# A change to a kernel

A Trainium2 kernel in Tile. Each change is traced through the code before it is run; then its result is given, and at the end why.

## The inputs

From the reference program:

~~~python
D_MODEL = 1024
BATCH = 1
SEQ = 512
DEPTH = 1
ROPE_THETA = 500000.0
EPS = 1e-6
Q_BLOCK = 128
NEG = -1e30
MLA_HEADS = 8
MLA_NOPE = 64
MLA_ROPE = 32
MLA_QK = MLA_NOPE + MLA_ROPE
MLA_V = 64
MLA_Q_LORA = 768
MLA_KV_LORA = 256
NSA_HEADS = 8
NSA_KV_GROUPS = 2
NSA_REP = NSA_HEADS // NSA_KV_GROUPS
NSA_HEAD = 64
NSA_ROT = NSA_HEAD // 4
CMP_LEN = 32
CMP_STRIDE = 16
CMP_HIDDEN = 256
SEL_LEN = 64
SEL_TOP = 8
SEL_Q_BLOCK = 64
WINDOW = 256
N_NSA_BRANCH = 3
FORCE_BONUS = 1e4
KV_W = NSA_KV_GROUPS * NSA_HEAD
N_BRANCH = 2
D_FF = -(-8 * D_MODEL // (3 * 256)) * 256
N_MOD = 6
IN_SIZES = (MLA_Q_LORA, MLA_KV_LORA, MLA_ROPE, NSA_HEADS * NSA_HEAD,
            KV_W, KV_W, KV_W, KV_W, KV_W, KV_W,
            NSA_HEADS * N_NSA_BRANCH, D_MODEL, D_MODEL)
D_IN = sum(IN_SIZES)
kernel_name = "hybrid_mla_nsa_adaln_block"
~~~

The reference program's inputs, by name, type and shape:

~~~text
x: float32 [1, 512, 1024]
c: float32 [1, 1024]
positions: int32 [1, 512]
ada_w: float32 [1, 1024, 6144]
ada_b: float32 [1, 6144]
norm1_gain: float32 [1, 1024]
w_in: float32 [1, 1024, 4408]
mla_q_a_gain: float32 [1, 768]
mla_w_q_b: float32 [1, 768, 768]
mla_kv_a_gain: float32 [1, 256]
mla_w_kv_b: float32 [1, 256, 1024]
mla_q_gain: float32 [1, 96]
mla_k_gain: float32 [1, 96]
nsa_q_gain: float32 [1, 64]
nsa_kc_gain: float32 [1, 64]
nsa_ks_gain: float32 [1, 64]
nsa_kw_gain: float32 [1, 64]
cmp_pos_k: float32 [1, 32, 64]
cmp_w1_k: float32 [1, 2048, 256]
cmp_w2_k: float32 [1, 256, 64]
cmp_pos_v: float32 [1, 32, 64]
cmp_w1_v: float32 [1, 2048, 256]
cmp_w2_v: float32 [1, 256, 64]
w_o_mla: float32 [1, 512, 1024]
w_o_nsa: float32 [1, 512, 1024]
w_out: float32 [1, 1024, 1024]
norm2_gain: float32 [1, 1024]
ffn_w_gate: float32 [1, 1024, 2816]
ffn_w_up: float32 [1, 1024, 2816]
ffn_w_down: float32 [1, 2816, 1024]
~~~

## The kernel

This version passes the check below. Parts that the changes do not touch are left out, as marked.

~~~python
from contextlib import ExitStack, nullcontext
import numpy as np
import concourse.bass as bass
import concourse.tile as tile
from concourse import mybir
from concourse._compat import with_exitstack
from concourse.masks import make_identity
F32 = mybir.dt.float32
F32R = mybir.dt.float32r
I32 = mybir.dt.int32
BF16 = mybir.dt.bfloat16
AF = mybir.ActivationFunctionType
ALU = mybir.AluOpType
AX = mybir.AxisListType
PSUM = bass.MemoryType.PSUM
DRAM = bass.MemoryType.DRAM
P = 128
S = 512
NT = S // P
D = 1024
KD = D // P
# ... lines 22 to 41 left out
Y_MODS = 6
# ... lines 43 to 51 left out
SEG_C = 2360
# ... lines 53 to 84 left out
        for _ in range(count - 1):
# ... lines 86 to 101 left out
def hybrid_block(ctx, tc, a, out, taps=None, stop=None):
    nc = tc.nc
    act, dve, pool, sp = nc.scalar, nc.vector, nc.gpsimd, nc.sync
# ... lines 105 to 118 left out
        def matmul(self, *args, **kw):
            self.note(nc.tensor.matmul(*args, **kw).ins)
        def transpose(self, *args, **kw):
            self.note(nc.tensor.transpose(*args, **kw).ins)
    pe = Paced()
    def tap(name, ap, dst=None):
        if taps is not None and name in taps:
            d = taps[name] if dst is None else dst(taps[name])
            sp.dma_start(out=d, in_=ap)
    def f32v(ap):
        return ap.bitcast(F32)
    def hi_of(dst, src, scale=1.0):
        act.activation(out=dst, in_=src, func=AF.Copy, scale=scale)
    def lo_of(dst, src, hi, eng=None):
        (eng or dve).tensor_tensor(out=dst, in0=src, in1=f32v(hi), op=ALU.subtract)
    def scope():
        return ctx.enter_context(ExitStack())
    cst = ctx.enter_context(tc.tile_pool(name="cst", bufs=1))
    wp = ctx.enter_context(tc.tile_pool(name="wp", bufs=4))
    mm = ctx.enter_context(tc.tile_pool(name="mm", bufs=4, space=PSUM))
    sc = ctx.enter_context(tc.tile_pool(name="sc", bufs=2, space=PSUM))
    tp = ctx.enter_context(tc.tile_pool(name="tp", bufs=2, space=PSUM))
    dr = ctx.enter_context(tc.tile_pool(name="dr", bufs=1, space=DRAM))
    ident = cst.tile([P, P], F32, name="ident")
# ... lines 143 to 149 left out
    hpool = hp.enter_context(tc.tile_pool(name="hpool", bufs=1))
    sp0 = s0.enter_context(tc.tile_pool(name="sp0", bufs=1, reuse_waits="tile"))
# ... lines 152 to 163 left out
        sp.dma_start(out=xt, in_=a["x"][0, t * P : (t + 1) * P, :])
        x_sb.append(xt)
    pt = tp.tile([P, S], F32, name="pt", tag="tp")
# ... lines 167 to 169 left out
    cols = cst.tile([P, 56], F32, name="cols")
    pt = tp.tile([P, S], F32, name="pt", tag="tp")
    pe.transpose(pt[:, :56], vec, ident[:56, :56])
    dve.tensor_copy(out=cols, in_=pt[:, :56])
    def rsqrt(dst, src, pool_, tag):
        n = src.shape[-1]
        rows = src.shape[0]
# ... lines 177 to 211 left out
    def wchunk(src, parts, n, eng_lo=None):
        raw = wp.tile([P, 1024], F32, name="raw", tag="raw")
        rv = raw[:, : parts * n].rearrange("p (a n) -> p a n", a=parts)
        sp.dma_start(out=rv, in_=src)
# ... lines 216 to 221 left out
    def rows(w, r0, parts, c0, n):
        return w[r0 : r0 + parts * P, c0 : c0 + n].rearrange("(a p) n -> p a n", p=P)
# ... lines 224 to 228 left out
    def turn_psum(nm):
        turn_at[0] += 1
        if turn_at[0] % 2:
            return tp.tile([P, 4, P], F32, name=nm, tag="tp")
        return sc.tile([P, 4, P], F32, name=nm, tag="sc")
    def run(gen):
        for _ in gen:
            pass
    def in_order(on):
        return tc.manual_schedule(engines={mybir.EngineType.PE}) if on else nullcontext()
    def steps(gen, n):
        for _ in range(n):
            if next(gen, "end") == "end":
                break
# ... lines 243 to 248 left out
    def weave(main, side, n=1, every=1):
        for i, _ in enumerate(main):
            if i % every == every - 1:
                steps(side, n)
    def mix(*pairs):
        todo = [[g, n, 0] for g, n in pairs if n]
        while todo:
            best = min(todo, key=lambda e: (e[2] + 0.5) / e[1])
            if next(best[0], "end") == "end":
                todo.remove(best)
            else:
                best[2] += 1
                yield
    class Side:
        def __init__(self):
            self.jobs = []
        def start(self, total, *quotas):
            self.total, self.at = total, 0
            self.jobs = [[g, q, 0] for g, q in quotas]
        def tick(self):
            self.at += 1
            for job in self.jobs:
                due = job[1] * self.at // self.total
# ... lines 272 to 274 left out
    def with_side(gen):
        for _ in gen:
            side.tick()
    def gemm_tok(A, w, kt, c0, n, consume, tag="", eng_lo=None):
        ps = [mm.tile([P, S], F32, name=f"g{tag}{t}", tag="mm") for t in range(NT)]
        for k0 in range(0, kt, 2):
            parts = min(2, kt - k0)
            h, l = wchunk(rows(w, k0 * P, parts, c0, n), parts, n, eng_lo)
            for i in range(parts):
                k = k0 + i
                for t in range(NT):
                    ah, al = A(k, t)
# ... lines 287 to 293 left out
    def gemm_wide(A, w, kt, c0, na, nb, consume_a, consume_b, hook=None, pair_first=False, eng_lo=None):
        pa = [mm.tile([P, S], F32, name=f"wa{t}", tag="mm") for t in range(NT)]
        pb = [sc.tile([P, 2, 256], F32, name=f"wb{j}", tag="sc") for j in range(2)]
        n = na + nb
        sa, sb = (slice(nb, n), slice(0, nb)) if pair_first else (slice(0, na), slice(na, n))
        ready = []
        def fetch(k):
            if hook is not None:
                hook(k)
            ready.append(wchunk(rows(w, k * P, 1, c0, n), 1, n, eng_lo))
        fetch(0)
        for k in range(kt):
            h, l = ready.pop()
            for t in range(NT):
                if t == 2 and k + 1 < kt:
                    fetch(k + 1)
                ah, al = A(k, t)
                for o, cs in ((pa[t][:, :na], sa), (pb[t // 2][:, t % 2, :nb], sb)):
                    first = k == 0 and (cs is sa or t % 2 == 0)
                    pe.matmul(o, ah, h[:, 0, cs], start=first, stop=False, skip_group_check=True)
                    pe.matmul(o, ah, l[:, 0, cs], start=False, stop=False, skip_group_check=True)
                    pe.matmul(o, al, h[:, 0, cs], start=False, stop=(k == kt - 1), skip_group_check=True)
# ... lines 316 to 323 left out
    hT = [(hpool.tile([P, S], F32R, name=f"hTh{k}"), hpool.tile([P, S], F32R, name=f"hTl{k}")) for k in range(KD)]
    modc = cst.tile([P, 6, KD], F32, name="modc")
    def mod_column(k):
        pm = tp.tile([P, S], F32, name="pm", tag="tp")
        terms, accs = [], {}
        for r0 in range(0, KD, 4):
            raw = sp0.tile([P, 1024], F32, name="araw", tag="araw", bufs=6)
            rv = raw.rearrange("p (r s n) -> p r s n", r=4, s=2)
            for i in range(2):
                sp.dma_start(out=rv[:, :, i, :], in_=rows(ada, r0 * P, 4, i * D + k * P, P))
            for r in range(r0, r0 + 4):
                s = csil[:, r : r + 1]
                src = raw[:, (r - r0) * 2 * P : (r - r0 + 1) * 2 * P]
# ... lines 337 to 340 left out
                nm = "accp" if on_pool else "acc"
                if nm not in accs:
                    accs[nm] = sp0.tile([P, 2 * P], F32, name=f"{nm}{k}", tag=nm, bufs=2)
                    first = True
                    terms.append((accs[nm], ones[:, 0:1]))
                else:
                    first = False
                acc = accs[nm]
                if on_pool and first:
# ... lines 350 to 354 left out
                elif first:
# ... lines 356 to 359 left out
    def mod_sum(k, pm, terms, part):
        j0, j1 = part
        for j in range(j0, j1):
            v, s = terms[j]
            for i in range(2):
                pe.matmul(pm[:, i : i + 1], v[:, i * P : (i + 1) * P], s, start=(j == 0 and i == 0), stop=(j == len(terms) - 1), skip_group_check=True)
        if j1 == len(terms):
            c = V_AB + k
            dve.tensor_tensor(out=modc[:, 0:2, k], in0=pm[:, 0:2], in1=cols[:, c : c + KD + 1 : KD], op=ALU.add)
# ... lines 369 to 371 left out
    def make_h(k):
        pt = tp.tile([P, S], F32, name=f"px{k}", tag="tp")
# ... lines 374 to 377 left out
        for t in range(NT):
            pe.transpose(pt[:, t * P : (t + 1) * P], x_sb[t][:, k * P : (k + 1) * P], ident)
        if k == 0:
            scale_x(P, 3 * P)
        elif k == 1:
            scale_x(3 * P, D)
        if k > 0:
            mod_sum(k, pm, terms, (0, n))
        dve.scalar_tensor_tensor(out=modc[:, 1, k : k + 1], in0=modc[:, 1, k : k + 1], scalar=1.0,
                                 in1=cols[:, V_N1 + k : V_N1 + k + 1], op0=ALU.add, op1=ALU.mult)
        h = sp0.tile([P, S], F32, name=f"h{k}", tag="h", bufs=2)
        a1, b1 = modc[:, 1, k : k + 1], modc[:, 0, k : k + 1]
        if k == 0:
            act.activation(out=hT[k][0], in_=pt, func=AF.Identity, scale=a1, bias=b1)
            dve.tensor_scalar(out=h, in0=pt, scalar1=a1, scalar2=b1, op0=ALU.mult, op1=ALU.add)
        else:
            act.activation(out=h, in_=pt, func=AF.Identity, scale=a1, bias=b1)
            hi_of(hT[k][0], h)
        lo_of(hT[k][1], h, hT[k][0])
    def hA(k, t):
        return hT[k][0][:, t * P : (t + 1) * P], hT[k][1][:, t * P : (t + 1) * P]
    w_in = a["w_in"][0]
# ... lines 400 to 406 left out
    VS = [[tab.tile([P, 2, P], F32R, name=f"V{j}_{t}") for t in range(NT)] for j in range(2)]
    gn = tab.tile([P, NT, 24], F32, name="gn")
    def stack_v(dst, src):
        hi_of(dst[:, :, 0:64], src)
        lo_of(dst[:, :, 64:128], src, dst[:, :, 0:64])
    def use_q(t, ps):
        act.activation(out=UQ[t].rearrange("p h d -> p (h d)"), in_=ps, func=AF.Copy)
    def use_c(t, ps):
        dve.tensor_copy(out=ZC[t].rearrange("p a b -> p (a b)"), in_=ps)
    def use_s(t, ps):
        act.activation(out=UK[t][:, 0:2, :].rearrange("p h d -> p (h d)"), in_=ps[:, 0:128], func=AF.Copy)
        stack_v(VS[0][t], ps[:, 128:256].rearrange("p (g d) -> p g d", g=2))
    def use_w(t, ps):
        act.activation(out=UK[t][:, 2:4, :].rearrange("p h d -> p (h d)"), in_=ps[:, 0:128], func=AF.Copy)
        stack_v(VS[1][t], ps[:, 128:256].rearrange("p (g d) -> p g d", g=2))
        dve.tensor_copy(out=gn[:, t, :], in_=ps[:, 256:280])
    def small_loads():
        kc_t = cst.tile([P, C_END], F32, name="consts")
        sp.dma_start(out=vec2[V_N2 : V_N2 + 8, :], in_=a["norm2_gain"].rearrange("o (k p) -> (o k) p", p=P))
        sp.dma_start(out=vec2[V_QA : V_QA + 6, :], in_=a["mla_q_a_gain"].rearrange("o (k p) -> (o k) p", p=P))
        sp.dma_start(out=vec2[V_KVA : V_KVA + 2, :], in_=a["mla_kv_a_gain"].rearrange("o (k p) -> (o k) p", p=P))
        sp.dma_start(out=vec2[V_PK : V_PK + 16, :], in_=a["cmp_pos_k"].rearrange("o (l two) d -> (o l) (two d)", two=2))
        sp.dma_start(out=vec2[V_PV : V_PV + 16, :], in_=a["cmp_pos_v"].rearrange("o (l two) d -> (o l) (two d)", two=2))
        posi = cst.tile([P, 5], I32, name="posi")
        pool.memset(posi, 0)
        pos_d = a["positions"]
        for t in range(NT):
            sp.dma_start(out=posi[:, t : t + 1], in_=pos_d[0, t * P : (t + 1) * P].rearrange("(p o) -> p o", o=1))
        cend = pos_d[0, 31:512].rearrange("(p o) -> p o", o=1)[0:481:16]
        for g in range(2):
            sp.dma_start(out=posi[32 * g : 32 * g + 31, 4:5], in_=cend)
        sp.dma_start(out=kc_t, in_=a["consts"])
        sp.dma_start(out=vec2[V_GQ : V_GQ + 1, 0:64], in_=a["mla_q_gain"][:, 0:64])
        sp.dma_start(out=vec2[V_GK : V_GK + 1, 0:64], in_=a["mla_k_gain"][:, 0:64])
        g_q = cst.tile([P, 32], F32, name="g_q")
        g_k = cst.tile([P, 32], F32, name="g_k")
        g_n = cst.tile([P, 4, 64], F32, name="g_n")
        sp.dma_start(out=g_q, in_=a["mla_q_gain"][:, 64:96].broadcast_to([P, 32]))
        sp.dma_start(out=g_k, in_=a["mla_k_gain"][:, 64:96].broadcast_to([P, 32]))
        for i, nm in enumerate(("nsa_q_gain", "nsa_ks_gain", "nsa_kw_gain", "nsa_kc_gain")):
            sp.dma_start(out=g_n[:, i, :], in_=a[nm].broadcast_to([P, 64]))
        return kc_t, posi, g_q, g_k, g_n
    with in_order(MAN_A):
        run(gemm_wide(hA, w_in, KD, SEG_B, 512, 256, use_q, use_c, hook=make_h, eng_lo=pool))
# ... lines 451 to 454 left out
    cols2 = cst.tile([P, 50], F32, name="cols2")
    pt = tp.tile([P, S], F32, name="pt", tag="tp")
    pe.transpose(pt[:, :50], vec2, ident[:50, :50])
# ... lines 458 to 461 left out
    onp = onp_st.enter_context(tc.tile_pool(name="onp", bufs=1, reuse_waits="tile"))
# ... lines 463 to 465 left out
    cpp = cp_st.enter_context(tc.tile_pool(name="cpp", bufs=1, side="right", reuse_waits="tile"))
# ... lines 467 to 469 left out
    posf = cst.tile([P, 5], F32, name="posf")
# ... lines 471 to 489 left out
    sin_t = cst.tile([P, 5, NF], F32, name="sin_t")
    nsin_t = cst.tile([P, 5, NF], F32, name="nsin_t")
# ... lines 492 to 497 left out
    c2m = cst.tile([P, NT, 2, 16], F32, name="c2m")
    c2n = cst.tile([P, 5, 2, 8], F32, name="c2n")
# ... lines 500 to 502 left out
    tap("cos", cos_t)
    tap("sin", sin_t)
    def rope(eng, x, c2, s, ns, pool_, tag):
        rows_, h, r = x.shape
        hf = r // 2
        B = pool_.tile([P, h, r], F32, name=f"rp_{tag}", tag=f"rp{h}_{r}", bufs=2)[:rows_]
# ... lines 509 to 518 left out
    KSO, KWO, KCO = 576, 32, (0, 544)
    dve.tensor_scalar(out=g_n[:, 0, :], in0=g_n[:, 0, :], scalar1=-0.125, scalar2=None, op0=ALU.mult)
    def split_dup(src, offs, n):
        for o in offs:
            hi_of(KH[:, :, o : o + n], src)
            lo_of(KL[:, :, o : o + n], src, KH[:, :, o : o + n])
    zA = [zap.tile([P, 1056], F32, name=f"zA{t}") for t in range(NT)]
    def use_a(c0):
        def f(t, ps):
            n = ps.shape[-1]
            if t % 2 == 0:
                act.activation(out=zA[t][:, c0 : c0 + n], in_=ps, func=AF.Copy)
# ... lines 531 to 533 left out
    def tables(t, lo, n):
        f = slice(0, 16) if n == 16 else slice(16, 24)
        c2 = c2m if n == 16 else c2n
        return c2[lo, t, :, :].rearrange("p a b -> p (a b)"), sin_t[lo, t, f], nsin_t[lo, t, f]
    FULL = slice(0, P)
    def norm_rows(xs, h, nm):
        ms = cpp.tile([P, NT, h], F32, name=f"ms{nm}")
        rs = cpp.tile([P, NT, h], F32, name=f"rs{nm}")
        for t in range(NT):
            sq = cpp.tile([P, h, 64], F32, name=f"sq{nm}{t}", tag="FF", bufs=1)
            act.activation(out=sq, in_=xs[t], func=AF.Square)
# ... lines 545 to 548 left out
        rsqrt(rsf, msf, cpp, f"n{nm}")
        yield rs
    def prep_q():
        for rs in norm_rows(UQ, 8, "q"):
            yield
        for t in range(NT):
# ... lines 555 to 558 left out
            tap("nq", u, lambda d, t=t: d[t * P : (t + 1) * P])
            yield
            pq = tp.tile([P, 4, P], F32, name=f"pq{t}", tag="tp")
            for j in range(4):
                pe.transpose(pq[:, j, :], u[:, 2 * j : 2 * j + 2, :].rearrange("p a b -> p (a b)"), ident)
            tcol = slice(t * P, (t + 1) * P)
            for par in range(2):
                top = slice(64 * par, 64 * par + 64)
                bot = slice(64 * (1 - par), 64 * (1 - par) + 64)
                hi_of(QS[top, par::2, tcol], pq[top, :, :])
                lo_of(QS[bot, par::2, tcol], pq[top, :, :], QS[top, par::2, tcol])
            yield
    def prep_k():
        for rs in norm_rows(UK, 4, "k"):
            yield
        for t in range(NT):
# ... lines 575 to 582 left out
            tap("nk", kd[:, :, 0, :], lambda d, t=t: d[t * P : (t + 1) * P])
            yield
            pk = tp.tile([P, 4, P], F32, name=f"pk{t}", tag="tp")
            for j in range(4):
                pe.transpose(pk[:, j, :], kd[:, j, :, :].rearrange("p a b -> p (a b)"), ident)
# ... lines 588 to 590 left out
    def prep_gates():
        ge = gn.rearrange("p t c -> p (t c)")
        act.activation(out=ge, in_=ge, func=AF.Exp, scale=-1.0)
# ... lines 594 to 599 left out
    def compress_blocks(i, nm):
        X2 = cpp.tile([P, 2, 528], F32, name=f"X2_{i}", tag="X2", bufs=1)
        pool.memset(X2[:, :, 511:528], 0.0)
        pt = tp.tile([P, S], F32, name="pt", tag="tp")
        for t in range(NT):
            pe.transpose(pt[:, t * P : (t + 1) * P], ZC[t][:, i, :], ident)
        act.activation(out=X2[0:64, 0, 0:512], in_=pt[0:64, :], func=AF.Copy)
        act.activation(out=X2[0:64, 1, 0:512], in_=pt[64:128, :], func=AF.Copy)
# ... lines 608 to 612 left out
        for half in range(2):
            hs = slice(8 * half, 8 * half + 8)
# ... lines 615 to 619 left out
            hi_of(FS[:, hs, 0:64], FF)
            lo_of(FS[:, hs, 64:128], FF, FS[:, hs, 0:64])
            yield
        cmp_state[i] = FS
    def compress_w1(i, nm):
        FS = cmp_state[i]
        ph = sc.tile([P, S], F32, name="ph", tag="sc") if i else mm.tile([P, S], F32, name="ph", tag="mm")
        cmp_state[i] = ph
        w1 = a[f"cmp_w1_{nm}"][0]
        for k0 in range(0, 16, 4):
            h, l = wchunk(rows(w1, k0 * P, 4, 0, 256), 4, 256)
            for j in range(4):
                pe.matmul(ph[:, :256], FS[:, k0 + j, :], h[:, j, :], start=(k0 + j == 0), stop=False)
                pe.matmul(ph[:, :256], FS[:, k0 + j, :], l[:, j, :], start=False, stop=(k0 + j == 15))
            yield
    def compress_w2(i, nm):
        ph = cmp_state[i]
        hd = cpp.tile([64, 256], F32, name=f"hid{i}", tag="hid", bufs=1)
        act.activation(out=hd, in_=ph[64:128, :256], func=AF.Copy)
# ... lines 639 to 641 left out
        pt = tp.tile([P, S], F32, name="pt", tag="tp")
        for j in range(2):
            pe.transpose(pt[:, j * 64 : (j + 1) * 64], hd[:, j * P : (j + 1) * P], ident[:64, :64])
# ... lines 645 to 647 left out
        pool.dma_start(out=w2, in_=a[f"cmp_w2_{nm}"][0].rearrange("(j p) d -> p j d", p=P))
        po = tp.tile([P, S], F32, name="po", tag="tp")
# ... lines 650 to 653 left out
    def compress_out(i, nm):
        po = cmp_state[i]
        if i == 0:
# ... lines 657 to 664 left out
            rope(dve, kcr[:, :, 0:16], *tables(4, slice(0, 64), 8), cpp, "kc")
            tap("kc", kcr)
# ... lines 667 to 669 left out
            pt = tp.tile([P, S], F32, name="pt", tag="tp")
            pe.transpose(pt[:, :64], kcd.rearrange("p a b -> p (a b)"), ident[:64, :64])
            split_dup(pt[:, :64].rearrange("p (g n) -> p g n", g=2), KCO, 32)
        else:
            for g in range(2):
                src = po[32 * g : 32 * g + 32, :64]
                hi_of(VC[:, g, 0:64], src)
                vt = cpp.tile([32, 64], F32, name=f"vt{g}", tag="vt", bufs=2)
                act.activation(out=vt, in_=src, func=AF.Copy)
                lo_of(VC[:, g, 64:128], vt, VC[:, g, 0:64])
        yield
    def part(gen, n):
        for _ in range(n):
            if next(gen, "end") == "end":
                return
            yield
# ... lines 686 to 688 left out
    st = cst.tile([P, NT, 2], F32, name="st")
    vq = cst.tile([P, NT], F32, name="vq")
    rkv = cst.tile([P, NT], F32, name="rkv")
    skp = cst.tile([P, NT], F32, name="skp")
    kpr = cst.tile([P, NT, 32], F32, name="kpr")
    dve.tensor_scalar(out=g_q, in0=g_q, scalar1=float(np.float32(-(MQK ** -0.5))), scalar2=None, op0=ALU.mult)
    vkv = cst.tile([P, NT], F32, name="vkv")
    rkv2 = cst.tile([P, NT], F32, name="rkv2")
    def tables_m(t):
        return c2m[:, t, :, :].rearrange("p a b -> p (a b)"), sin_t[:, t, 0:16], nsin_t[:, t, 0:16]
    def latent_stats(pool_):
# ... lines 700 to 706 left out
            yield
        dve.tensor_scalar(out=vq, in0=st[:, :, 0], scalar1=EPS / QL, scalar2=EPS * EPS, op0=ALU.mult, op1=ALU.add)
        dve.tensor_scalar(out=vkv, in0=st[:, :, 1], scalar1=1.0 / KVL, scalar2=EPS, op0=ALU.mult, op1=ALU.add)
        rsqrt(rkv, vkv, cst, "kv")
        dve.tensor_tensor(out=rkv2, in0=rkv, in1=rkv, op=ALU.mult)
        dve.tensor_scalar(out=rkv2, in0=rkv2, scalar1=1.0 / MQK, scalar2=None, op0=ALU.mult)
        dve.tensor_scalar(out=skp, in0=skp, scalar1=1.0 / MQK, scalar2=EPS, op0=ALU.mult, op1=ALU.add)
        yield
    segb2 = gemm_wide(hA, w_in, KD, SEG_B + 768, 280, 256, use_w, use_s, pair_first=True)
    pq, pk = prep_q(), prep_k()
    K, V = (0, "k"), (1, "v")
    prep = chain(compress_blocks(*K), part(pq, 5), compress_w1(*K), part(pq, 4), compress_w2(*K), compress_blocks(*V),
                 compress_out(*K), pq, compress_w1(*V), part(pk, 5), compress_w2(*V), pk, compress_out(*V), prep_gates())
    weave(segb2, prep, 1, 1)
    sega = chain(*[gemm_tok(hA, w_in, KD, SEG_A + c0, 352, use_a(c0), tag=f"a{c0}") for c0 in (0, 352, 704)])
    weave(sega, prep, 2, 1)
    run(prep)
    for t in range(NT):
        tap("z", zA[t], lambda d, t=t: d[t * P : (t + 1) * P, 0:1056])
    cp_st.close()
# ... lines 727 to 751 stand in the diff
            if i + lead < len(jobs):
# ... lines 753 to 780 stand in the diff
            return strip_src["pool"].tile([P, 1024], F32, name="strip", tag="strip", bufs=2)
        return wp.tile([P, 1024], F32, name="raw", tag="raw")
    def mods():
        late = []
        def finish(acc, m, slot, hf):
            pm = tp.tile([P, S], F32, name="pm", tag="tp")
            for i in range(4):
                pe.matmul(pm[:, i : i + 1], acc[:, i * P : (i + 1) * P], ones[:, 0:1], start=True, stop=True)
            j = V_AB + m * KD + hf * 4
            dve.tensor_tensor(out=modc[:, slot, hf * 4 : hf * 4 + 4], in0=pm[:, 0:4], in1=cols[:, j : j + 4], op=ALU.add)
            if slot == 3 and hf == 1:
                scale_column(3, cols2[:, V_N2 : V_N2 + KD])
        for m, slot in ((2, 4), (3, 2), (4, 3), (5, 5)):
            for hf in range(2):
                acc = mcp.tile([P, S], F32, name="macc", tag="macc", bufs=2)
                for r0 in range(0, KD, 2):
                    raw = strip()
                    sp.dma_start(out=raw.rearrange("p (r n) -> p r n", r=2), in_=rows(ada, r0 * P, 2, m * D + hf * S, S))
                    for r in range(2):
                        src = raw[:, r * S : (r + 1) * S]
# ... lines 801 to 813 left out
    def mod_rows(slot, dst, pool_):
        for hf in range(2):
            pm = tp.tile([P, S], F32, name="pm", tag="tp")
            for i in range(4):
                k = 4 * hf + i
                dg = pool_.tile([P, P], F32, name="dg", tag="dg", bufs=2)
                dve.tensor_scalar(out=dg, in0=ident, scalar1=modc[:, slot, k : k + 1], scalar2=None, op0=ALU.mult)
                pe.matmul(pm[:, i * P : (i + 1) * P], ones, dg, start=True, stop=True)
            act.activation(out=dst[:, hf * S : (hf + 1) * S], in_=pm, func=AF.Copy)
    gates_gen = gates()
    yn_gen = y_nsa()
    mods_gen = mods()
    on_h = [onp.tile([P, S], F32R, name=f"onh{j}") for j in range(4)]
    on_l = [onp.tile([P, S], F32R, name=f"onl{j}") for j in range(4)]
    def nsa_scores(nat, t, g, state):
# ... lines 829 to 833 left out
        wo, co = KWO + P * (3 - t), KCO[0] if t == 3 else KCO[1]
        lo_c = min(wo, co)
        wn = P * nw + 32
        state[:] = [sel, win, cm]
        for r in range(4):
# ... lines 839 to 845 left out
            wv = pw[:, wo - lo_c : wo - lo_c + P * nw]
            dve.tensor_tensor(out=cm[:, r, :], in0=pw[:, co - lo_c : co - lo_c + 32],
                              in1=kc_t[:, C_CMP + 32 * t : C_CMP + 32 * t + 32], op=ALU.add)
            dve.tensor_tensor_reduce(out=s2[:, : P * nw], in0=wv, in1=kc_t[:, C_WIN : C_WIN + P * nw],
                                     scale=1.0, scalar=3e38, op0=ALU.add, op1=ALU.min, accum_out=mn[:, 1:2])
            act.activation(out=s2[:, : P * nw], in_=s2[:, : P * nw], func=AF.Exp, scale=-1.0, bias=mn[:, 1:2], accum_out=sm[:, r, 2:3])
            win.append(s2)
            ps = sc.tile([P, S], F32, name="ps", tag="sc")
# ... lines 854 to 856 left out
            dve.tensor_tensor_reduce(out=s1[:, :nk], in0=ps[:, :nk], in1=kc_t[:, C_MASK + 512 - nk : C_MASK + 512],
                                     scale=1.0, scalar=3e38, op0=ALU.add, op1=ALU.min, accum_out=mn[:, 0:1])
            act.activation(out=s1[:, :nk], in_=s1[:, :nk], func=AF.Exp, scale=-1.0, bias=mn[:, 0:1], accum_out=sm[:, r, 1:2])
# ... lines 860 to 864 left out
        act.activation(out=cm, in_=cm, func=AF.Exp, scale=-1.0)
# ... lines 866 to 873 left out
    def nsa_values(nat, t, g, state):
        nw = min(t + 1, 3)
        sel, win, cm = state
        av = mm.tile([P, S], F32, name="av", tag="mm")
# ... lines 878 to 880 left out
        for bi, (kk, src, j, v) in enumerate(blocks):
            pt = tp.tile([P, 4, P], F32, name="pt", tag="tp")
            for r in range(4):
                s_ap = src[:, r, :] if j is None else src[r][:, j * P : (j + 1) * P]
                pe.transpose(pt[:kk, r, :], s_ap, ident)
# ... lines 886 to 888 left out
            hi_of(phi, pt)
            lo_of(plo, pt, phi)
# ... lines 891 to 895 left out
        tcol = slice(t * P, (t + 1) * P)
        for par in range(2):
            top = slice(64 * par, 64 * par + 64)
            bot = slice(64 * (1 - par), 64 * (1 - par) + 64)
            act.activation(out=of[top, :, :], in_=avv[bot, :, par, :], func=AF.Copy)
            dve.tensor_tensor(out=of[top, :, :], in0=of[top, :, :], in1=avv[top, :, par, :], op=ALU.add)
        for j in range(2):
            hi_of(on_h[2 * g + j][:, tcol], of[:, j, :])
            lo_of(on_l[2 * g + j][:, tcol], of[:, j, :], on_h[2 * g + j][:, tcol], pool)
        yield
    with tc.tile_pool(name="nat", bufs=2, side="right", reuse_waits="tile") as nat, in_order(MAN_D):
        pe.pace = PACE_D
        spill_src["pool"] = nat
        units = [(t, g) for t in range(NT) for g in range(2)]
        states = [[] for _ in units]
        nb = lambda u: 1 + units[u][0] + 1 + min(units[u][0] + 1, 3) + 1
        stats = latent_stats(nat)
        side.start(5 * len(units) + sum(nb(u) for u in range(len(units))), (gates_gen, D_GATES), (stats, 60))
        with_side(nsa_scores(nat, *units[0], states[0]))
        for u in range(len(units)):
            pairs = [(nsa_values(nat, *units[u], states[u]), nb(u))]
            if u + 1 < len(units):
                pairs.append((nsa_scores(nat, *units[u + 1], states[u + 1]), 5))
            with_side(mix(*pairs))
    spill_src.clear()
    pe.pace = 0
    fill_at[1] = EF_POOL
    tab_st.close()
    if taps is not None and "onT" in taps:
        for j in range(4):
            sp.dma_start(out=taps["onT"][0, j * P : (j + 1) * P, :], in_=f32v(on_h[j]))
            sp.dma_start(out=taps["onT"][1, j * P : (j + 1) * P, :], in_=f32v(on_l[j]))
    if stop == "nsa":
        return
    mc_st = scope()
    mcp = mc_st.enter_context(tc.tile_pool(name="mcp", bufs=1, side="right", reuse_waits="tile"))
    mt_st = scope()
    mt = mt_st.enter_context(tc.tile_pool(name="mt", bufs=1, side="right", reuse_waits="tile"))
    qn = [mt.tile([P, NH, MQK], F32, name=f"qn{t}") for t in range(NT)]
    kn = [mt.tile([P, NH, MQK], F32, name=f"kn{t}") for t in range(NT)]
    VM = [mt.tile([P, NH, P], F32R, name=f"VM{t}") for t in range(NT)]
    with tc.tile_pool(name="mp", bufs=1, side="right", reuse_waits="tile") as mp:
        cT = [None] * 8
        def latent_cols(*ks):
            for k in ks:
                pt = turn_psum("pt")
                for t in range(NT):
                    pe.transpose(pt[:, t, :], zA[t][:, k * P : (k + 1) * P], ident)
# ... lines 944 to 948 left out
                hi_of(ch, pt, gcol)
                dve.scalar_tensor_tensor(out=cl, in0=pt, scalar=gcol, in1=f32v(ch), op0=ALU.mult, op1=ALU.subtract)
                yield
        run(latent_cols(6, 7))
        steps(gates_gen, E0_GATES)
# ... lines 954 to 964 left out
        def use_q(c):
            hs = slice(4 * c, 4 * c + 4)
            def f(t, ps):
# ... lines 968 to 970 left out
                act.activation(out=qn[t][:, hs, :], in_=pv, func=AF.Copy)
# ... lines 972 to 974 left out
                if t == NT - 1:
                    dve.scalar_tensor_tensor(out=msq[:, c], in0=msq[:, c], scalar=1.0 / MQK, in1=each_t(vq, 4), op0=ALU.mult, op1=ALU.add)
                    rsqrt(flat(rsq[:, c]), flat(msq[:, c]), mp, f"q{c}")
                    for u in range(NT):
                        dve.tensor_tensor(out=qn[u][:, hs, :], in0=qn[u][:, hs, :],
                                          in1=rsq[:, c, u, :].unsqueeze(2).broadcast_to([P, 4, MQK]), op=ALU.mult)
                        tap("mq", qn[u][:, hs, :], lambda d: d[u * P : (u + 1) * P, hs])
            return f
        def use_kv(c):
            hs = slice(4 * c, 4 * c + 4)
            def f(t, ps):
# ... lines 986 to 989 left out
                act.activation(out=kn[t][:, hs, 0:64], in_=pv[:, :, 0:64], func=AF.Copy)
                hi_of(VM[t][:, hs, 0:64], pv[:, :, 64:128], rkv[:, t : t + 1])
                dve.scalar_tensor_tensor(out=VM[t][:, hs, 64:128], in0=pv[:, :, 64:128], scalar=rkv[:, t : t + 1],
                                         in1=f32v(VM[t][:, hs, 0:64]), op0=ALU.mult, op1=ALU.subtract)
                if t == NT - 1:
# ... lines 995 to 1002 left out
                    for u in range(NT):
                        dve.tensor_tensor(out=kn[u][:, hs, 0:64], in0=kn[u][:, hs, 0:64],
                                          in1=rsk[:, c, u, :].unsqueeze(2).broadcast_to([P, 4, 64]), op=ALU.mult)
                        tap("mk", kn[u][:, hs, :], lambda d: d[u * P : (u + 1) * P, hs])
            return f
        side.start(2 * 7 + 2 * 8, (gates_gen, E_GATES), (mods_gen, E_MODS))
        for c in range(2):
            with_side(mix((gemm_tok(sel_ct(6), a["mla_w_kv_b"][0], 2, 512 * c, 512, use_kv(c), tag=f"k{c}"), 5), (part(q_cols, 3), 3)))
# ... lines 1011 to 1018 left out
    omp = omp_st.enter_context(tc.tile_pool(name="omp", bufs=1, reuse_waits="tile"))
    om_h = [omp.tile([P, S], F32R, name=f"omh{j}") for j in range(4)]
    om_l = [omp.tile([P, S], F32R, name=f"oml{j}") for j in range(4)]
    def mla_heads(mat, h, qk):
        for nm, src, gc in (("q", qn, V_GQ), ("k", kn, V_GK)):
            gcol = cols2[:MQK, gc : gc + 1]
            pt = tp.tile([P, S], F32, name="pt", tag="tp")
            for t in range(NT):
                pe.transpose(pt[:MQK, t * P : (t + 1) * P], src[t][:, h, :], ident)
            th = qkp.tile([P, S], F32R, name=f"{nm}h", tag=f"{nm}h")[:MQK]
            tl = qkp.tile([P, S], F32R, name=f"{nm}l", tag=f"{nm}l")[:MQK]
            hi_of(th, pt[:MQK], gcol)
# ... lines 1031 to 1033 left out
    def mla_scores(mat, h, qk, sl):
# ... lines 1035 to 1037 left out
        for t in range(NT):
            nk = P * (t + 1)
            tcol = slice(t * P, (t + 1) * P)
            ps = sc.tile([P, S], F32, name="ps", tag="sc")
            pe.matmul(ps[:, :nk], qh[:, tcol], kh[:, :nk], start=True, stop=False)
            pe.matmul(ps[:, :nk], qh[:, tcol], kl[:, :nk], start=False, stop=False)
            pe.matmul(ps[:, :nk], ql[:, tcol], kh[:, :nk], start=False, stop=True)
            s1 = mat.tile([P, nk], F32, name="s1", tag=f"s{t}")
            dve.tensor_tensor_reduce(out=s1, in0=ps[:, :nk], in1=kc_t[:, C_MASK + 512 - nk : C_MASK + 512],
                                     scale=1.0, scalar=3e38, op0=ALU.add, op1=ALU.min, accum_out=mn[:, t : t + 1])
            act.activation(out=s1, in_=s1, func=AF.Exp, scale=-1.0, bias=mn[:, t : t + 1], accum_out=sm[:, t : t + 1])
# ... lines 1049 to 1056 left out
    def mla_values(mat, h, sl):
        av = mm.tile([P, S], F32, name="av", tag="mm")
        for j in range(NT):
            pt = tp.tile([P, S], F32, name="pt", tag="tp")
            for t in range(j, NT):
                pe.transpose(pt[:, t * P : (t + 1) * P], sl[t][:, j * P : (j + 1) * P], ident)
            w = slice(j * P, S)
            phi = mat.tile([P, S], F32R, name="phi", tag="phi")
            plo = mat.tile([P, S], F32R, name="plo", tag="plo")
            hi_of(phi[:, w], pt[:, w])
            lo_of(plo[:, w], pt[:, w], phi[:, w])
# ... lines 1068 to 1071 left out
        top = slice(64 * par, 64 * par + 64)
        bot = slice(64 * (1 - par), 64 * (1 - par) + 64)
# ... lines 1074 to 1076 left out
        act.activation(out=of[top, :], in_=av[bot, :], func=AF.Copy)
        dve.tensor_tensor(out=of[top, :], in0=of[top, :], in1=av[top, :], op=ALU.add)
        if par == 1:
            hi_of(om_h[h // 2], of)
            lo_of(om_l[h // 2], of, om_h[h // 2], pool)
        yield
    with tc.tile_pool(name="mat", bufs=2, side="right", reuse_waits="tile") as mat, in_order(MAN_F):
        pe.pace = PACE_F
        spill_src["pool"] = mat
        qk = [[] for _ in range(NH)]
        sl = [[] for _ in range(NH)]
        side.start(12 * NH, (chain(gates_gen, yn_gen), F_FILL), (mods_gen, F_MODS))
        with_side(mla_heads(mat, 0, qk[0]))
        with_side(mix((mla_scores(mat, 0, qk[0], sl[0]), 5), (mla_heads(mat, 1, qk[1]), 2)))
        for h in range(NH):
            pairs = [(mla_values(mat, h, sl[h]), 5)]
            if h + 1 < NH:
                pairs.append((mla_scores(mat, h + 1, qk[h + 1], sl[h + 1]), 5))
            if h + 2 < NH:
                pairs.append((mla_heads(mat, h + 2, qk[h + 2]), 2))
            with_side(mix(*pairs))
        pe.pace = 0
        run(gates_gen)
        run(yn_gen)
    pe.gate = pe.last
    mt_st.close()
    if taps is not None and "omT" in taps:
        for j in range(4):
            sp.dma_start(out=taps["omT"][0, j * P : (j + 1) * P, :], in_=f32v(om_h[j]))
            sp.dma_start(out=taps["omT"][1, j * P : (j + 1) * P, :], in_=f32v(om_l[j]))
    if stop == "mla":
        return
# ... lines 1109 to 1167 stand in the diff
    onp_st.close()
    hp.close()
    if stop == "mg":
        return
    x2p = ctx.enter_context(tc.tile_pool(name="x2p", bufs=1, reuse_waits="tile"))
    x2 = [x2p.tile([P, D], F32, name=f"x2_{t}") for t in range(NT)]
    gt2 = x2p.tile([P, D], F32, name="gt2")
    h2T = [(x2p.tile([P, S], F32R, name=f"h2h{k}"), x2p.tile([P, S], F32R, name=f"h2l{k}")) for k in range(KD)]
    for t in range(NT):
        sp.dma_start(out=x2[t], in_=a["x"][0, t * P : (t + 1) * P, :])
    hp2_st = scope()
    hp2 = hp2_st.enter_context(tc.tile_pool(name="hp2", bufs=1, side="right", reuse_waits="tile"))
    s2 = hp2.tile([P, 2, NT], F32, name="ss2")
    r2 = hp2.tile([P, NT], F32, name="r2")
    def use_o(c):
        cs = slice(c * S, (c + 1) * S)
        def f(t, ps):
            tm = hp2.tile([P, S], F32, name="tm", tag="tm", bufs=2)
            dve.tensor_tensor(out=tm, in0=ps, in1=gt[:, cs], op=ALU.mult)
            dve.tensor_tensor(out=x2[t][:, cs], in0=x2[t][:, cs], in1=tm, op=ALU.add)
            junk = hp2.tile([P, S], BF16, name="junk", tag="junk", bufs=2)
            act.activation(out=junk, in_=x2[t][:, cs], func=AF.Square, accum_out=s2[:, c, t : t + 1])
        return f
    def mA(k, t):
        return mTh[:, k, t * P : (t + 1) * P], mTl[:, k, t * P : (t + 1) * P]
    def out_pairs():
        wt = {}
        use = use_o(1)
        for q in range(2):
            ps = {t: mm.tile([P, S], F32, name=f"wo{t}", tag="mm") for t in (2 * q, 2 * q + 1)}
            for k0 in range(0, KD, 2):
                if q == 0:
                    wt[k0] = wchunk(rows(a["w_out"][0], k0 * P, 2, S, S), 2, S)
                h, l = wt[k0]
                for i in range(2):
                    k = k0 + i
                    for t in ps:
                        ah, al = mA(k, t)
                        pe.matmul(ps[t], ah, h[:, i, :], start=(k == 0), stop=False)
                        pe.matmul(ps[t], ah, l[:, i, :], start=False, stop=False)
                        pe.matmul(ps[t], al, h[:, i, :], start=False, stop=(k == KD - 1))
                yield
            for t in ps:
                use(t, ps[t])
            yield
    def make_h2(q):
        ts = slice(2 * q, 2 * q + 2)
        tcol = slice(2 * q * P, (2 * q + 2) * P)
        v = s2[:, 0, ts]
# ... lines 1217 to 1233 stand in the diff
                dve.tensor_scalar(out=h2, in0=pt[:, i], scalar1=modc[:, 3, k : k + 1], scalar2=modc[:, 2, k : k + 1], op0=ALU.mult, op1=ALU.add)
                h2 = h2.rearrange("p a b -> p (a b)")
                hi_of(h2T[k][0][:, tcol], h2)
# ... lines 1237 to 1247 stand in the diff
    steps(wo, 5)
    run(mix((wo, 5), (make_h2(0), 5)))
    for t in range(NT):
        tap("x2", x2[t], lambda d, t=t: d[t * P : (t + 1) * P])
    mid = {}
    wg, wu, wd = a["ffn_w_gate"][0], a["ffn_w_up"][0], a["ffn_w_down"][0]
    GU = (("g", wg), ("u", wu))
    def gu_psum():
        return {(nm, i): mm.tile([P, S], F32, name=f"f{nm}{i}", tag="mm") for nm in "gu" for i in range(2)}
    def gu_matmuls(ps, nm, k0, hl, toks, clear):
        for kk in range(4):
            k = k0 + kk
            for i in range(2):
                h, l = (w[:, kk, i * P : (i + 1) * P] for w in hl)
                o = ps[nm, i][:, toks]
                xh, xl = (v[:, toks] for v in h2T[k])
                pe.matmul(o, h, xh, start=clear and k == 0, stop=False, skip_group_check=True)
                pe.matmul(o, h, xl, start=False, stop=False, skip_group_check=True)
                pe.matmul(o, l, xh, start=False, stop=(k == KD - 1), skip_group_check=True)
    def gu_finish(f0, ps):
        for i in range(2):
# ... lines 1269 to 1273 left out
            hi_of(mh, sg)
            lo_of(ml, sg, mh)
            mid[f0 + i] = (mh, ml)
    def gate_up(f0):
        ps = gu_psum()
        for k0 in range(0, KD, 4):
            for nm, w in GU:
                hl = wchunk(rows(w, k0 * P, 4, f0 * P, 256), 4, 256)
                gu_matmuls(ps, nm, k0, hl, slice(0, S), True)
# ... lines 1283 to 1285 left out
    def first_gate_up():
        ps = gu_psum()
        wt = {}
        for q in range(2):
            for k0 in range(0, KD, 4):
                for nm, w in GU:
                    if q == 0:
                        wt[nm, k0] = wchunk(rows(w, k0 * P, 4, 0, 256), 4, 256)
                    gu_matmuls(ps, nm, k0, wt[nm, k0], slice(2 * q * P, (2 * q + 2) * P), q == 0)
                    yield ps
    first = first_gate_up()
    rest = make_h2(1)
    for _ in range(4):
        ps_first = next(first)
        steps(rest, 1)
    run(rest)
    run(first)
# ... lines 1303 to 1309 left out
    def store(c, t, ps):
        cs = slice(c * S, (c + 1) * S)
        tm = fp.tile([P, S], F32, name="tm", tag="tm", bufs=2)
        dve.tensor_tensor(out=tm, in0=ps, in1=gt2[:, cs], op=ALU.mult)
        dve.tensor_tensor(out=x2[t][:, cs], in0=x2[t][:, cs], in1=tm, op=ALU.add)
        return cs
    def down(f0, f1, last):
        for c in range(2):
            ps = [mm.tile([P, S], F32, name=f"d{t}", tag="mm") for t in range(NT)]
            tail = last and c == 1
            wt = []
            for f in range(f0, f1, 2):
                wt.append((f, wchunk(rows(wd, f * P, 2, c * S, S), 2, S)))
                if not tail:
                    down_matmuls(ps, range(NT), wt.pop(), f0, f1)
            for t in range(NT):
# ... lines 1326 to 1328 left out
                if last:
                    sp.dma_start(out=out[0, t * P : (t + 1) * P, cs], in_=x2[t][:, cs])
    def down_matmuls(ps, toks, w, f0, f1):
        f, (h, l) = w
        for i in range(2):
            k = f + i
            mh, ml = mid[k]
            for t in toks:
                tcol = slice(t * P, (t + 1) * P)
                pe.matmul(ps[t], mh[:, tcol], h[:, i, :], start=(k == f0), stop=False)
                pe.matmul(ps[t], mh[:, tcol], l[:, i, :], start=False, stop=False)
                pe.matmul(ps[t], ml[:, tcol], h[:, i, :], start=False, stop=(k == f1 - 1))
    parts = ((0, 8), (8, 16), (16, 22))
    for i, (f0, f1) in enumerate(parts):
        for f in range(f0, f1, 2):
            if f > 0:
                run(mix((gate_up(f), 5), (part(mods_gen, 4), 4)))
        if i == 0:
            run(mods_gen)
            mod_rows(5, gt2, fp)
        down(f0, f1, i == len(parts) - 1)
_INS = ["x", "c", "positions", "ada_w", "ada_b", "norm1_gain", "w_in", "mla_q_a_gain", "mla_w_q_b",
# ... lines 1351 to 1369 left out
~~~

## The check

Each version is built for the chip and then run in the instruction-level simulator with its race detector on. The run must end, and the outputs must be finite and agree with the reference within bounds. A version can fail by a data race, a semaphore race, a deadlock, NaN or inf, wrong values, a read of memory that it has not written, or a refusal by the build. The simulator fills memory that was never written with NaN and refuses most reads of bytes that still belong to an earlier tile. Tile gives a tile its slot at its first write; tiles of one tag take their slots in the order in which the code first writes them, while other ready work may be reordered; a deadlock over slots is found when the kernel is built.

## Change 1, to the kernel above

~~~diff
--- before.py
+++ after.py
@@ -727,25 +727,21 @@
     zb_st.close()
     if stop == "nprep":
         return
-    spilled = [dr.tile([NT, P, S], F32, name=f"spill{i}") for i in range(6)]
-    def pair_mm(ps, t, A, h, l, first, last):
-        o = ps[t // 2][:, t % 2, :]
-        pe.matmul(o, A[0], h, start=first and t % 2 == 0, stop=False, skip_group_check=True)
-        pe.matmul(o, A[0], l, start=False, stop=False, skip_group_check=True)
-        pe.matmul(o, A[1], h, start=False, stop=last, skip_group_check=True)
-    def pair_psum(nm):
-        return [mm.tile([P, 2, 256], F32, name=nm, tag="mm") for _ in range(2)]
+    spilled = [dr.tile([4, P, S], F32, name=f"spill{i}") for i in range(6)]
+    def turned_mm(ps, cols, A, h, l, first, last):
+        for i, o in enumerate(ps):
+            c = slice(cols + i * P, cols + (i + 1) * P)
+            pe.matmul(o, h[:, c], A[0], start=first, stop=False)
+            pe.matmul(o, h[:, c], A[1], start=False, stop=False)
+            pe.matmul(o, l[:, c], A[0], start=False, stop=last)
     spill_src = {}
-    def spill(ps, col):
+    def spill(ps, at):
         if "pool" in spill_src:
-            gs = spill_src["pool"].tile([P, 1024], F32, name="gs", tag="gs", bufs=1)
+            gs = spill_src["pool"].tile([P, S], F32, name="gs", tag="gs", bufs=2)
         else:
-            gs = wp.tile([P, 1024], F32, name="gs", tag="raw")
-        gs = gs.rearrange("p (a n) -> p a n", a=4)
-        for j in range(2):
-            act.activation(out=gs[:, 2 * j : 2 * j + 2, :], in_=ps[j], func=AF.Copy)
-        o = col % S
-        sp.dma_start(out=spilled[col // S][:, :, o : o + 256].rearrange("t p n -> p t n"), in_=gs)
+            gs = wp.tile([P, 1024], F32, name="gs", tag="raw")[:, :S]
+        act.activation(out=gs, in_=ps, func=AF.Copy)
+        sp.dma_start(out=spilled[at // 4][at % 4], in_=gs)
     def ahead(jobs, lead=1, eng=lambda: None):
         ready = [wchunk(*job, eng()) for job in jobs[:lead]]
         for i in range(len(jobs)):
@@ -753,28 +749,26 @@
                 ready.append(wchunk(*jobs[i + lead], eng()))
             yield ready.pop(0)
     def gates():
-        jobs = [(rows(w_in, k0 * P, 4, SEG_C + c, 256), 4, 256) for c in range(0, 2 * D, 256) for k0 in (0, 512 // P)]
+        jobs = [(rows(w_in, 0, KD, SEG_C + c, P), KD, P) for c in range(0, 2 * D, P)]
         for i, (h, l) in enumerate(ahead(jobs, 1, fill_lo)):
-            if i % 2 == 0:
-                ps = pair_psum("gp")
-            for j in range(4):
-                k = 4 * (i % 2) + j
-                for t in range(NT):
-                    pair_mm(ps, t, hA(k, t), h[:, j, :], l[:, j, :], k == 0, k == KD - 1)
+            ps = mm.tile([P, S], F32, name="gp", tag="mm")
+            for k in range(KD):
+                turned_mm([ps], 0, hT[k], h[:, k, :], l[:, k, :], k == 0, k == KD - 1)
                 if k == KD - 1:
-                    spill(ps, 256 * (i // 2))
-                yield
+                    spill(ps, i)
+                if k % 2:
+                    yield
     def y_nsa():
         jobs = [(rows(a["w_o_nsa"][0], 0, 4, c, 256), 4, 256) for c in range(0, D, 256)]
         for i, (h, l) in enumerate(ahead(jobs, 1, fill_lo)):
-            ps = pair_psum("yn")
-            for k in range(4):
-                for t in range(NT):
-                    tcol = slice(t * P, (t + 1) * P)
-                    pair_mm(ps, t, (on_h[k][:, tcol], on_l[k][:, tcol]), h[:, k, :], l[:, k, :], k == 0, k == 3)
-                if k == 3:
-                    spill(ps, 2 * D + 256 * i)
-                yield
+            for j in range(2):
+                ps = mm.tile([P, S], F32, name="yn", tag="mm")
+                for k in range(4):
+                    turned_mm([ps], j * P, (on_h[k], on_l[k]), h[:, k, :], l[:, k, :], k == 0, k == 3)
+                    if k == 3:
+                        spill(ps, 16 + 2 * i + j)
+                    if k % 2:
+                        yield
     strip_src = {}
     def strip():
         if "pool" in strip_src:
@@ -1109,59 +1103,45 @@
     mg_st = scope()
     mgp = mg_st.enter_context(tc.tile_pool(name="mgp", bufs=1, side="right", reuse_waits="tile"))
     gt = mgp.tile([P, D], F32, name="gt0")
-    mgd = [mgp.tile([P, D], F32, name=f"mg{t}") for t in range(NT)]
     mTh = mgp.tile([P, KD, S], F32R, name="mTh")
     mTl = mgp.tile([P, KD, S], F32R, name="mTl")
     gx_st = scope()
     gxp = gx_st.enter_context(tc.tile_pool(name="gxp", bufs=1, side="right", reuse_waits="tile"))
     gl = {}
-    def fetch(c, t):
+    def fetch(k):
+        c, j = k // 4, k % 4
         load = []
-        for b, (tag, bufs) in enumerate((("gm", 4), ("gs", 2))):
-            gx = gxp.tile([P, S], F32, name=tag, tag=tag, bufs=bufs)
-            sp.dma_start(out=gx, in_=spilled[2 * b + c][t])
-            act.activation(out=gx, in_=gx, func=AF.Sigmoid)
+        for b, tag in enumerate(("gm", "gs", "yn")):
+            gx = gxp.tile([P, S], F32, name=tag, tag=tag, bufs=4)
+            sp.dma_start(out=gx, in_=spilled[2 * b + c][j])
+            if b < 2:
+                act.activation(out=gx, in_=gx, func=AF.Sigmoid)
             load.append(gx)
-        gl[t] = load[0]
-        m = mgd[t][:, c * S : (c + 1) * S]
-        sp.dma_start(out=m, in_=spilled[4 + c][t])
-        pool.tensor_tensor(out=m, in0=m, in1=load[1], op=ALU.mult)
+        pool.tensor_tensor(out=load[2], in0=load[2], in1=load[1], op=ALU.mult)
+        gl[k] = load[0], load[2]
     ym_chunks = ahead([(rows(a["w_o_mla"][0], k0 * P, 2, c * S, S), 2, S) for c in range(2) for k0 in (0, 2)], YM_AHEAD)
     def y_mla(c):
-        ps = [mm.tile([P, S], F32, name=f"gym{t}", tag="mm") for t in range(NT)]
+        ps = [mm.tile([P, S], F32, name=f"gym{t}", tag="mm") for t in range(4)]
         for k0 in (0, 2):
             h, l = next(ym_chunks)
             for i in range(2):
                 k = k0 + i
-                for t in range(NT):
-                    tcol = slice(t * P, (t + 1) * P)
-                    pe.matmul(ps[t], om_h[k][:, tcol], h[:, i, :], start=(k == 0), stop=False)
-                    pe.matmul(ps[t], om_h[k][:, tcol], l[:, i, :], start=False, stop=False)
-                    pe.matmul(ps[t], om_l[k][:, tcol], h[:, i, :], start=False, stop=(k == 3))
+                turned_mm(ps, 0, (om_h[k], om_l[k]), h[:, i, :], l[:, i, :], k == 0, k == 3)
             pe.gate = None
-            fetch(c, k0)
-            fetch(c, k0 + 1)
-            yield
-        for t in range(NT):
-            m = mgd[t][:, c * S : (c + 1) * S]
-            dve.tensor_tensor(out=gl[t], in0=ps[t], in1=gl[t], op=ALU.mult)
-            pool.tensor_tensor(out=m, in0=m, in1=gl[t], op=ALU.add)
-            yield
-    def turn_merged(c):
-        ks = slice(4 * c, 4 * c + 4)
-        for t in range(NT):
-            tcol = slice(t * P, (t + 1) * P)
-            pt = tp.tile([P, 4, P], F32, name="pt", tag="tp")
-            for i in range(4):
-                k = 4 * c + i
-                pe.transpose(pt[:, i, :], mgd[t][:, k * P : (k + 1) * P], ident)
-            hi_of(mTh[:, ks, tcol], pt)
-            lo_of(mTl[:, ks, tcol], pt, mTh[:, ks, tcol])
+            fetch(4 * c + k0)
+            fetch(4 * c + k0 + 1)
+            yield
+        for j in range(4):
+            k = 4 * c + j
+            g, m = gl[k]
+            dve.tensor_tensor(out=g, in0=ps[j], in1=g, op=ALU.mult)
+            pool.tensor_tensor(out=m, in0=m, in1=g, op=ALU.add)
+            hi_of(mTh[:, k, :], m)
+            lo_of(mTl[:, k, :], m, mTh[:, k, :])
+            tap("mg", m, lambda d: d[k * P : (k + 1) * P])
             yield
     run(mix((y_mla(0), 6), (part(mods_gen, Y_MODS), Y_MODS)))
-    run(mix((y_mla(1), 6), (turn_merged(0), 4), (part(mods_gen, Y_MODS), Y_MODS)))
-    for t in range(NT):
-        tap("mg", mgd[t], lambda d, t=t: d[t * P : (t + 1) * P])
+    run(mix((y_mla(1), 6), (part(mods_gen, Y_MODS), Y_MODS)))
     gx_st.close()
     omp_st.close()
     qk_st.close()
@@ -1217,17 +1197,18 @@
         dve.tensor_tensor(out=v, in0=v, in1=s2[:, 1, ts], op=ALU.add)
         dve.tensor_scalar(out=v, in0=v, scalar1=1.0 / D, scalar2=EPS, op0=ALU.mult, op1=ALU.add)
         rsqrt(r2[:, ts], v, hp2, f"x2{q}")
+        xs = [hp2.tile([P, D], F32, name="xs", tag="xs", bufs=4) for _ in range(2)]
         for t in (2 * q, 2 * q + 1):
             if t % 2 == 0:
-                dve.tensor_scalar(out=mgd[t], in0=x2[t], scalar1=r2[:, t : t + 1], scalar2=None, op0=ALU.mult)
+                dve.tensor_scalar(out=xs[t % 2], in0=x2[t], scalar1=r2[:, t : t + 1], scalar2=None, op0=ALU.mult)
             else:
-                act.activation(out=mgd[t], in_=x2[t], func=AF.Copy, scale=r2[:, t : t + 1])
+                act.activation(out=xs[t % 2], in_=x2[t], func=AF.Copy, scale=r2[:, t : t + 1])
         yield
         for k0 in range(0, KD, 2):
             pt = tp.tile([P, 2, 2, P], F32, name="pt", tag="tp")
             for i in range(2):
                 for j in range(2):
-                    pe.transpose(pt[:, i, j, :], mgd[2 * q + j][:, (k0 + i) * P : (k0 + i + 1) * P], ident)
+                    pe.transpose(pt[:, i, j, :], xs[j][:, (k0 + i) * P : (k0 + i + 1) * P], ident)
             for i in range(2):
                 k = k0 + i
                 h2 = hp2.tile([P, 2, P], F32, name="h2", tag="h2", bufs=4)
@@ -1237,11 +1218,7 @@
                 lo_of(h2T[k][1][:, tcol], h2, h2T[k][0][:, tcol], pool if k % 2 else dve)
             yield
     wo = gemm_tok(mA, a["w_out"][0], KD, 0, S, use_o(0), tag="wo0")
-    turn = turn_merged(1)
-    for _ in range(2):
-        steps(wo, 1)
-        steps(turn, 2)
-    run(turn)
+    steps(wo, 2)
     mod_rows(4, gt, mgp)
     run(mix((wo, 6), (part(mods_gen, W_MODS), W_MODS)))
     wo = out_pairs()
~~~

### Trace

1. Hunks in the diff's order.
- H1: `spilled` becomes six DRAM tiles `[4, P, S]`. `pair_mm`/`pair_psum` become `turned_mm` (weights stationary, activations moving). `spill` takes one [P, 512] PSUM tile. Tag `gs` goes from one 4 KiB slot to two of 2 KiB, or the first half of a `raw` tile in `wp`.
- H2: `gates` takes sixteen chunks of 8 parts x 128 columns, and `y_nsa` keeps four chunks of 256 columns. Each group holds one `mm` tile instead of two.
- H3: `mgd` and `turn_merged` go. `fetch(k)` loads `gm`, `gs`, `yn` (4 slots each). `y_mla` forms the merged result already turned and writes `mTh`, `mTl`.
- H4: `make_h2` uses `xs` from `hp2`, 4 slots of 4 KiB, instead of `mgd`.
- H5: the `turn_merged(1)` interleaving goes, and `steps(wo, 2)` stays.

2. `turned_mm` orientation. A matmul gives stationary.T @ moving. `h[:, c]` is [128 input channels, 128 output channels] and `A[0]` is `hT[k][0]`, [128 input channels, 512 tokens]. The output is [128 output channels, 512 tokens], 2048 bytes, which is exactly one bank. The trailing F32R operands appear in this same arrangement in `gu_matmuls`, with 512 tokens moving. Operand legality closes on partition counts of 128 and N = 512. The parameter name `cols` hides the outer tile, but the body uses it only as an integer.

3. Accumulation flags. For `gates`, k=0 sends `start=True` on its first product only; k=1..6 send no start or stop; k=7 puts stop on `l x A[0]`. The three products are Wh·Xh, Wh·Xl and Wl·Xh, the same split as before. In `y_mla` four tiles are interleaved, with one `start` each. The Trainium skill's PSUM page says that a starting matmul clears the written bits over the whole 2 KiB bank. Does one group's start clear another's bits? Each tile fills its own bank, so no second group shares it.

4. Index arithmetic of `gates`. Jobs are c = 0, 128, ..., 1920, so i = 0..15. `rows(w_in, 0, 8, SEG_C + c, 128)` covers all 1024 rows, and `raw[:, :1024]` holds 8 x 128. Spill i=0 goes to `spilled[0][0]`, i=7 to `spilled[1][3]`, i=8 (gate column 1024) to `spilled[2][0]`, i=15 to `spilled[3][3]`. The step count is 16 jobs x 4 yields = 64; the old one was 16 x 4 = 64. The quotas `D_GATES`, `E_GATES` and `F_FILL` therefore still meet the same total.

5. `y_nsa`. Job i, half j takes columns `j*P..` of a 256-wide chunk, so the output channel chunk is 2i+j, at `16 + 2i + j`: 16..23, that is `spilled[4]` and `spilled[5]`. Yields are 4 x 2 x 2 = 16, formerly 4 x 4 = 16. `on_h[k]` is [channel, 512 tokens], complete by phase F because `nsa_values` ran to its end in phase D.

6. `spill`. ACT reads the PSUM tile and writes `gs` [P, 512]; the DMA writes `spilled[a][b]`, also [P, 512]. In the `wp` branch only `[:, :S]` is written and only that is read. Can `gs` be overwritten while its DMA reads? It is a pool tile, so the next holder waits for release after the DMA. Size is 2 x 2 KiB against 1 x 4 KiB, equal.

7. `mm` slots. In phases D and F the tiles of tag `mm` take their slots in code order. `av` and one group tile are open, with at most another `av` following: three of four, formerly more. Each group's release needs only an ACT copy into `gs`, whose slot needs an older DMA. No PE instruction later in the order is needed, so no cycle closes there.

8. Phase E is harder. `gemm_tok` for `q` holds four `mm` tiles and reads more than one chunk. Could a gates group be blocked behind those tiles while its `gs`, in tag `raw`, stands before a chunk that the gemm still needs? That would be a cycle: gs waits for gp, gp for the gemm, the gemm for a later `raw`. It needs the whole group of four steps to start and end between the gemm's first and last chunk. The kv gemms have kt=2, one chunk fetched before any yield, so they are immune. The ticks total 2*7 + 2*8 = 30: each kv mix has 5+3 = 8, leaving 7 for each other gemm. Seven minus four consumer steps leaves three chunk steps, hence two ticks between first and last chunk. Four gates steps in two ticks require `E_GATES` near 60 of 64. Phases D and F also draw from those 64. The constant is in left-out lines, but such a value is implausible. A group that starts before the gemm takes its slot first and finishes without the gemm. No `in_order` is opened in the printed lines of phase E, so PE may run the free group first.

9. Chunk tiles in that window. Previously a chunk also lasted four steps with one chunk ahead. The blocked group holds its own and the next, as the first half of an old group did. Release now depends on one tile instead of two. `raw` gets sixteen spills at most instead of eight, each freed by a short DMA. No new holder remains indefinitely.

10. `fetch(k)`. k=0: c=0, j=0 reads `spilled[0][0]`, `[2][0]`, `[4][0]`. k=5: `spilled[1][1]`, `[3][1]`, `[5][1]`, written with at = 5, 13, 21. k=7: `[1][3]`, `[3][3]`, `[5][3]`. All match channel chunk k. Are they written before being read? `run(gates_gen)` and `run(yn_gen)` end phase F, and the DRAM tiles are tracked by Tile, so the completion waits follow. Sigmoid is applied for b=0,1 and not to `yn`, as before.

11. `y_mla`. Chunk (c, k0) has 512 output columns, and `ps[t]` takes columns t*128, so it is channel chunk 4c+t. It multiplies `gl[4c+j][0]`, fetched by `fetch(4c)` through `fetch(4c+3)` before the finishing loop. DVE reads one PSUM and one SBUF input, within the one-PSUM-input rule. GpSimd touches only `m` and `g`, both SBUF. `hi_of` and `lo_of` fill `mTh[:, k, :]` and `mTl[:, k, :]` over 512 tokens. Yields are 2+4 = 6, equal to the quota. For c=1, `fetch(4)` needs a fifth `gm`, `gs`, `yn`; chunk k=0 has its last readers already in code, so the slots free.

12. Removed turn. Does any reader of `mTh` precede its write? `run(mix((y_mla(1), 6), ...))` writes k=4..7 before `wo` is stepped. `mA` reads [channel, token slice t], the layout written. `wo` gets 2 steps before `mod_rows(4, gt, mgp)`, as formerly, so `gt` is written before `use_o` reads it.

13. `make_h2`. q=0 allocates two `xs` and q=1 two more, filling four slots. `xs[t % 2]` for t = 2q, 2q+1 is indices 0, 1, and the transposes read `xs[j]` for t = 2q+j. Both are fully written beforehand. No printed line still names `mgd`, `pair_mm` or `turned_merged` helpers; left-out lines cannot be judged.

14. Space. Gate merge: `mgd` 16 KiB and `gxp` 12 KiB give 28 before; `gxp` is now 12 x 2 = 24 KiB. Later: 16 KiB of `mgd` leave and 16 KiB of `xs` come. There is no growth.

15. Correction to step 13: the removed helper is `turn_merged`; both its calls go with it in the diff. The `mg` tap changes layout but acts only with `taps` given.

16. Weighing. Values, indices, slots and space all agree. The riskiest new access is `fetch` reading `spilled` by channel chunk; `spilled[at // 4][at % 4]` closes it. The residue is the phase E slot cycle of step 8, which two ticks between chunks make very unlikely. The forecast is that the version passes.

Verdict before the run: it passes the check (chance of passing: 87 in 100).

### Result

The version passed the check.

## Why change 1 passed

A near version was refused by the build:

~~~text
ValueError: Not enough space for pool "cpp" with 22.71875 kb per partition, max_allocated=0 in MemoryType.SB. There was 22.65625 kb per partition left
  Pool allocated at kernel.py:466
  line 1341, in kernel: hybrid_block(tc, aps, out)
~~~

From that version to this one:

~~~diff
--- before.py
+++ after.py
@@ -737,5 +737,8 @@
     spill_src = {}
     def spill(ps, at):
-        gs = spill_src["pool"].tile([P, S], F32, name="gs", tag="gs", bufs=2)
+        if "pool" in spill_src:
+            gs = spill_src["pool"].tile([P, S], F32, name="gs", tag="gs", bufs=2)
+        else:
+            gs = wp.tile([P, 1024], F32, name="gs", tag="raw")[:, :S]
         act.activation(out=gs, in_=ps, func=AF.Copy)
         sp.dma_start(out=spilled[at // 4][at % 4], in_=gs)
@@ -909,5 +912,5 @@
                 pairs.append((nsa_scores(nat, *units[u + 1], states[u + 1]), 5))
             with_side(mix(*pairs))
-    spill_src["pool"] = cst
+    spill_src.clear()
     pe.pace = 0
     fill_at[1] = EF_POOL
~~~

The place that could most easily have broken is where a gate spill is staged outside the phases that have their own pool. The near version set `spill_src["pool"] = cst` after the `nat` phase, and `spill` then asked that pool for tag `gs`, `[P, S]` F32, `bufs=2`. That is 2 x 2 KiB = 4 KiB per partition in `cst`, which is entered on `ctx` and stays open for the whole kernel. Its space is therefore missing even in the earlier phase of `cpp`.

The message gives 22.71875 kb needed and 22.65625 kb left, a shortfall of 0.0625 kb, or 64 bytes. This version clears the entry and uses `wp.tile([P, 1024], F32, name="gs", tag="raw")[:, :S]`, an existing slot of an existing tag. Only the half that is used is written by `act.activation` and read by the DMA. `cst` no longer holds the 4 KiB, which by that arithmetic would leave about 26.66 kb for `cpp` (derived, not printed by a run).

The deciding rule, that pools open together must fit in a partition, comes from the message. The values agree because `spilled[at // 4][at % 4]` and `fetch(k)` use the same channel chunk: k = 5 reads `spilled[1][1]`, `[3][1]`, `[5][1]`, written with at = 5, 13, 21.

On a chip. No chip run of this version is shown, and a pass in the simulator leaves that open.

The trace in hindsight. The forecast was right. Steps 4, 5, 10 and 11 decided the values. Step 6 describes the `wp` branch correctly but tests it only for reuse and the size of `gs`. Step 14 sums only the merge and `hp2` buffers, so the tight space around `cpp` was never considered.

One figure is false. Step 8 says that four gates steps in two ticks require `E_GATES` near 60. The quota is rounded down at each tick (`job[1] * self.at // self.total`), so with 30 ticks any value above 45 can give four steps in some pair of ticks. The margin was smaller than the trace claimed. 

Step 7's count of `mm` slots passes over left-out lines, where the tile behind `pw` is made. Step 8 rests on the unseen `E_GATES` and the left-out line that runs the q gemms. The successful build settles the doubt about a slot cycle in phase E for these constants only.

To carry over. When a staging tile is moved between pools, check how long the receiving pool stays open: a new tag in a pool open for the whole kernel takes space from every phase, while reuse of an existing tag of sufficient size adds none.
